# A change to a kernel

A Trainium2 kernel in Tile. Each change is traced through the code before it is run; then its result is given, and at the end why.

## The inputs

From the reference program:

~~~python
D_MODEL = 1024
BATCH = 1
SEQ = 1024
DEPTH = 2
MEM_LEN = 256
EPS = 1e-6
GLA_HEADS = 4
GLA_DV = 96
GLA_DK = 48
GLA_QK = GLA_HEADS * GLA_DK
GLA_WIDTH = GLA_HEADS * GLA_DV
GLA_GATE_RANK = 16
GLA_TAU = 16.0
GLA_CHUNK = 64
CONV_WIDTH = 256
CONV_K = 3
MLA_HEADS = 6
MLA_NOPE = 64
MLA_ROPE = 32
MLA_V = 64
MLA_Q_RANK = 256
MLA_KV_RANK = 256
MLA_WIDTH = MLA_HEADS * MLA_V
ROPE_BASE = 10000.0
Q_BLOCK = 128
D_MIX = GLA_WIDTH + CONV_WIDTH + MLA_WIDTH
MEM_HEADS = 4
MEM_HEAD_DIM = 128
MEM_INNER = MEM_HEADS * MEM_HEAD_DIM
IN_SPLITS = (GLA_QK, GLA_QK, GLA_WIDTH, GLA_GATE_RANK, GLA_WIDTH,
             CONV_WIDTH, CONV_WIDTH, CONV_WIDTH, CONV_WIDTH,
             MLA_Q_RANK, MLA_KV_RANK, MLA_ROPE, MLA_WIDTH)
IN_WIDTH = sum(IN_SPLITS)
kernel_name = 'hybrid_gla_shortconv_mla_memory_trunk'
_drawn_inputs = setup_inputs
def setup_inputs(seed: int = 0) -> dict:
    key = jax.random.key(seed)
    ks = jax.random.split(key, 24)
    f32 = jnp.float32
    def dense(k, fan_in, fan_out):
        return jax.random.normal(k, (DEPTH, fan_in, fan_out), f32) * (fan_in ** -0.5)
    def gain(k, n):
        return 1.0 + 0.02 * jax.random.normal(k, (DEPTH, n), f32)
    x = jax.random.normal(ks[0], (BATCH, SEQ, D_MODEL), f32)
    mem = jax.random.normal(ks[1], (BATCH, MEM_LEN, D_MODEL), f32)
    offset = jax.random.randint(ks[2], (BATCH, 1), 0, 1024, dtype=jnp.int32)
    positions = jnp.arange(SEQ, dtype=jnp.int32)[None, :] + offset
    return {
        'x': x,
        'mem': mem,
        'positions': positions,
        'norm_mix': gain(ks[3], D_MODEL),
        'w_in': dense(ks[4], D_MODEL, IN_WIDTH),
        'gla_w_gate': dense(ks[5], GLA_GATE_RANK, GLA_QK),
        'gla_b_gate': 0.02 * jax.random.normal(ks[6], (DEPTH, GLA_QK), f32),
        'gla_norm': gain(ks[7], GLA_DV),
        'conv_w': jax.random.normal(ks[8], (DEPTH, CONV_K, CONV_WIDTH), f32) * (CONV_K ** -0.5),
        'mla_q_norm': gain(ks[9], MLA_Q_RANK),
        'mla_w_uq': dense(ks[10], MLA_Q_RANK, MLA_HEADS * (MLA_NOPE + MLA_ROPE)),
        'mla_kv_norm': gain(ks[11], MLA_KV_RANK),
        'mla_w_ukv': dense(ks[12], MLA_KV_RANK, MLA_HEADS * (MLA_NOPE + MLA_V)),
        'w_out': dense(ks[13], D_MIX, D_MODEL),
        'norm_xattn': gain(ks[14], D_MODEL),
        'norm_mem': gain(ks[15], D_MODEL),
        'mem_wq': dense(ks[16], D_MODEL, MEM_INNER),
        'mem_wk': dense(ks[17], D_MODEL, MEM_INNER),
        'mem_wv': dense(ks[18], D_MODEL, MEM_INNER),
        'mem_wo': dense(ks[19], MEM_INNER, D_MODEL),
        'norm_final': 1.0 + 0.02 * jax.random.normal(ks[20], (D_MODEL,), f32),
    }
def setup_inputs(seed=0):
    import zlib
    import numpy as np
    out = dict(_drawn_inputs(seed))
    spreads = {}
    factors = {'gla_b_gate': 8.0,
     'gla_norm': 5.538,
     'mla_q_norm': 8.0,
     'mla_kv_norm': 8.0,
     'norm_xattn': 8.0,
     'norm_mem': 8.0,
     'norm_final': 2.95}
    for name, (base, spread) in spreads.items():
        noise = np.random.default_rng([zlib.crc32(name.encode()), seed]).standard_normal(out[name].shape)
        drawn = base * np.exp(spread * noise) if base else spread * noise
        out[name] = __import__('jax').numpy.asarray(drawn.astype(out[name].dtype))
    for name, factor in factors.items():
        out[name] = (out[name] * factor).astype(out[name].dtype)
    return out
~~~

## The kernel

This version passes the check below. Parts that the changes do not touch are left out, as marked.

~~~python
import math
from contextlib import ExitStack
import numpy as np
import concourse.bass as bass
import concourse.tile as tile
from concourse import mybir
from concourse._compat import with_exitstack
F32 = mybir.dt.float32
F32R = mybir.dt.float32r
I32 = mybir.dt.int32
U32 = mybir.dt.uint32
AF = mybir.ActivationFunctionType
ALU = mybir.AluOpType
AX = mybir.AxisListType
P = 128
D = 1024
S = 1024
NT = S // P
KT = D // P
DEPTH = 2
MEM = 256
EPS = 1e-6
DK = 48
DV = 96
CH = 64
NCHUNK = S // CH
TAU = 16.0
HEADS = 6
MHEADS = 4
SCALE = 1.0 / math.sqrt(96)
XSCALE = 1.0 / math.sqrt(128)
NWIN = 25
NEG = -1e30
def weave(*gens):
    live = [[g, n, 0.0] for g, n in gens]
    while live:
        for item in list(live):
            item[2] += item[1]
            while item[2] >= 1.0:
                item[2] -= 1.0
                try:
                    next(item[0])
                except StopIteration:
                    live.remove(item)
                    break
def chain(*gens):
    for g in gens:
        yield from g
def run(g):
    for _ in g:
        pass
BUFS = {"s": 64, "p": 8, "pt": 6, "tq": 1}
BANKS = {"mm": 2, "S": 3, "t": 2, "v": 1}
class Trunk:
    def __init__(self, ctx, tc, A, depth=DEPTH, dbg=None):
        self.tc = tc
        self.nc = tc.nc
        self.A = A
        self.depth = depth
        self.dbg = dbg or {}
        self.cp = ctx.enter_context(tc.tile_pool(name="cp", bufs=1))
        self.sp = ctx.enter_context(tc.tile_pool(name="sp", bufs=1))
        self.wp = ctx.enter_context(tc.tile_pool(name="wp", bufs=1))
        self.mp = ctx.enter_context(tc.tile_pool(name="mp", bufs=1))
        self.dp = ctx.enter_context(tc.tile_pool(name="dp", bufs=1, space=bass.MemoryType.DRAM))
        self.pp = ctx.enter_context(tc.tile_pool(name="pp", bufs=1, space=bass.MemoryType.PSUM))
    def g(self, name, dtype=F32, tag="s", shape=None):
        return self.sp.tile(shape or [P, 512], dtype, tag=tag, bufs=BUFS[tag], name=name)
    def g2(self, name, dtype=F32, tag="s"):
        return [self.g(f"{name}_{c}", dtype, tag) for c in range(2)]
    def parts(self, name):
        return self.g2(name + "_h", F32R), self.g2(name + "_l", F32R)
    def psum(self, tag, name, shape=None):
        return self.pp.tile(shape or [P, 512], F32, tag=tag, bufs=BANKS[tag], name=name)
    def small(self, name, n=4):
        return self.mp.tile([P, n], F32, tag="small", bufs=16, name=name)
    def wload(self, ap, shape, name):
        nc = self.nc
        raw = self.wp.tile(shape, F32, tag="wr", bufs=2, name=name + "_r")
        hi = self.wp.tile(shape, F32R, tag="w", bufs=6, name=name + "_h")
        lo = self.wp.tile(shape, F32R, tag="w", bufs=6, name=name + "_l")
        nc.sync.dma_start(raw, ap)
        n = shape[1]
        nc.scalar.copy(hi, raw)
        step = max(1, n // 2)
        for a in range(0, n, step):
            b = slice(a, a + step)
            self.sub(nc.gpsimd, lo[:, b], raw[:, b], hi[:, b])
        return hi, lo
    def wtile(self, ap, name, k=KT):
        hi, lo = self.wload(ap.rearrange("p (k c) -> p k c", k=k), [P, k, ap.shape[1] // k], name)
        return lambda kk: (hi[:, kk, :], lo[:, kk, :])
    def sub(self, eng, lo, src, hi):
        eng.tensor_tensor(lo, src, hi.bitcast(F32), op=ALU.subtract)
    def mul(self, eng, out, a, b):
        eng.tensor_tensor(out, a, b, op=ALU.mult)
    def split(self, hi, lo, src, g=None, eng=None):
        nc = self.nc
        eng = eng or nc.vector
        if g is None:
            nc.scalar.copy(hi, src)
            self.sub(eng, lo, src, hi)
        else:
            nc.scalar.activation(hi, src, AF.Copy, scale=g)
            nc.vector.scalar_tensor_tensor(lo, src, g, hi.bitcast(F32), op0=ALU.mult, op1=ALU.subtract)
    def setup(self):
        nc, A, cp = self.nc, self.A, self.cp
        self.ident = cp.tile([P, P], F32, name="ident")
        nc.sync.dma_start(self.ident, A["c_ident"])
        self.ones = cp.tile([P, P], F32, name="ones")
        nc.vector.memset(self.ones, 1.0)
        self.eps = cp.tile([P, 1], F32, name="eps")
        nc.vector.memset(self.eps, EPS)
        self.gains = cp.tile([P, A["gains"].shape[1]], F32, name="gains")
        nc.sync.dma_start(self.gains, A["gains"])
    def setup2(self):
        nc, A, cp = self.nc, self.A, self.cp
        self.tri = cp.tile([P, P], F32, name="tri")
        nc.sync.dma_start(self.tri, A["c_tri"])
        self.gmask = cp.tile([P, P], F32, name="gmask")
        nc.sync.dma_start(self.gmask, A["c_gmask"])
        self.cmask = cp.tile([P, 256], F32, name="cmask")
        nc.sync.dma_start(self.cmask, A["c_cmask"])
        self.dup = cp.tile([64, P], F32, name="dup")
        nc.sync.dma_start(self.dup, A["c_dup"])
        self.atb = []
        for i in range(2):
            a = cp.tile([P, 2 * P], F32, name=f"atb{i}")
            nc.gpsimd.memset(a, 0.0)
            self.atb.append(a)
        self.atn = 0
    def gain(self, l, what, i=0):
        off = GOFF[(l, what)] + i
        return self.gains[:, off : off + 1]
    def rope_args(self):
        nc, A, cp = self.nc, self.A, self.cp
        self.te = cp.tile([P, S], F32, name="te")
        self.to = cp.tile([P, S], F32, name="to")
        posi = self.g("posi", I32, "p")
        for c in range(2):
            nc.sync.dma_start(
                posi[64 * c : 64 * c + 64], A["positions"][:, c * 512 : c * 512 + 512].broadcast_to([64, 512])
            )
# ... lines 144 to 151 left out
        for inv, pieces in RED:
            e.tensor_scalar(n, ang, inv, magic, op0=ALU.mult, op1=ALU.add)
            e.tensor_scalar(n, n, -magic, 1.0, op0=ALU.add, op1=ALU.mult)
            for c in pieces:
                e.scalar_tensor_tensor(ang, n, -c, ang, op0=ALU.mult, op1=ALU.add)
        nc.scalar.activation(n, ang, AF.Abs)
        e.tensor_scalar(ang, ang, cb, cc, op0=ALU.mult, op1=ALU.add)
        e.scalar_tensor_tensor(ang, n, ca, ang, op0=ALU.mult, op1=ALU.add)
        pi = float(np.float32(math.pi))
        if pi > math.pi:
# ... lines 162 to 166 left out
    def rope_tables(self):
        nc = self.nc
        for c in range(2):
            cs = slice(c * 512, c * 512 + 512)
            src = self.ang[64 * c : 64 * c + 64]
            nc.scalar.activation(self.te[64:128, cs], src, AF.Sin)
            nc.scalar.activation(self.to[0:64, cs], src, AF.Sin)
        ins = nc.scalar.preload_act_table_set("natural_log_exp_and_others")
        self.tc.keep_in_program_order(ins)
        return ins
    def rstd_half(self, acc, out, n, name, scale=None, tag="mm"):
        nc = self.nc
        ps = self.psum(tag, f"{name}_ms")
        nc.tensor.matmul(ps, self.ones, acc, start=True, stop=True)
        nc.scalar.activation(out, ps, AF.Ln, scale=1.0 / n, bias=self.eps)
        nc.scalar.activation(out, out, AF.Exp, scale=-0.5)
        if scale is not None:
            nc.vector.tensor_scalar(out, out, scale, None, op0=ALU.mult)
    def begin_stream(self, l, what):
        self.xn = []
        self.acc = None
        self.norm_of = (l, what)
    def absorb(self, m, ht, c, name, src=None):
        nc = self.nc
        l, what = self.norm_of
        if c == 0:
            self.xn.append(self.parts(f"{name}_x{m}"))
            if m == 0:
                self.acc = self.g2(f"{name}_acc", tag="p")
        xh, xl = self.xn[m]
        s = ht if src is None else src
        self.split(xh[c], xl[c], s, self.gain(l, what, m))
        if m == 0:
            nc.scalar.activation(self.acc[c], s, AF.Square)
# ... lines 201 to 204 left out
        nc.sync.dma_start(self.hd[m][c], ht)
    def mm3(self, ps, a, b, first, last, **k):
        nc = self.nc
        nc.tensor.matmul(ps, a[0], b[0], start=first, stop=False, **k)
        nc.tensor.matmul(ps, a[0], b[1], start=False, stop=False, **k)
        nc.tensor.matmul(ps, a[1], b[0], start=False, stop=last, **k)
    def proj(self, ps, w, xs, c):
        n = len(xs)
        for k in range(n):
            xh, xl = xs[k]
            self.mm3(ps, w(k), (xh[c], xl[c]), k == 0, k == n - 1)
    def prelude(self):
        nc, A = self.nc, self.A
        self.hd = [[self.dp.tile([P, 512], F32, name=f"hd{m}_{c}") for c in range(2)] for m in range(KT)]
# ... lines 219 to 236 left out
    def mem_prelude(self):
        nc, A = self.nc, self.A
        self.memd = [self.dp.tile([P, 2, MEM], F32, name=f"memd{g}") for g in range(4)]
# ... lines 240 to 267 left out
    def win(self, l, i, name, dst, tags=("mm",)):
        nc = self.nc
        w = self.wtile(self.A["w_in"][l, i], f"win{l}_{i}")
        for c in range(2):
            ps = self.psum(tags[c % len(tags)], f"{name}_ps{c}")
            self.proj(ps, w, self.x1, c)
            nc.vector.tensor_tensor(dst(c), ps, self.R[c], op=ALU.mult)
            yield
    def silu(self, g, name):
        nc = self.nc
        tmp = self.g(name, tag="pt")
        nc.gpsimd.tensor_scalar(tmp, g, -40.0, 3e38, op0=ALU.max, op1=ALU.min)
        nc.scalar.activation(tmp, tmp, AF.Exp, scale=-1.0)
        nc.scalar.activation(tmp, tmp, AF.Ln, bias=1.0)
        nc.scalar.activation(tmp, tmp, AF.Exp, scale=-1.0)
        self.mul(nc.gpsimd, g, g, tmp)
    def gate(self, l, i, dram, name):
        gs = []
        def dst(c):
            gs.append(self.g(f"{name}_{c}", tag="pt"))
            return gs[-1]
        n = 0
        for _ in self.win(l, i, name, dst):
            self.silu(gs[n], f"{name}s_{n}")
            self.nc.sync.dma_start(dram[n], gs[n])
            n += 1
            yield
    def in_qk(self, l, p, tags=(("mm",), ("mm",))):
        self.gq[p] = self.g2(f"gq{l}_{p}")
        yield from self.win(l, 5 * p, f"gq{l}_{p}", lambda c: self.gq[p][c], tags[0])
        self.gk[p] = self.g2(f"gk{l}_{p}")
        yield from self.win(l, 5 * p + 1, f"gk{l}_{p}", lambda c: self.gk[p][c], tags[1])
# ... lines 300 to 316 left out
    def gla_front(self, l, p):
        nc = self.nc
        bias = self.gain(l, "gbias", p)
        dec = self.mp.tile([P, NCHUNK], F32, tag="dec", bufs=2, name=f"dec{l}_{p}")
        self.dec[p] = dec
        q0 = self.gq[p]
# ... lines 323 to 349 left out
    def gla_start(self, l):
        nc = self.nc
        self.dec = [None, None]
        self.wg = self.g(f"wg{l}", shape=[16, 2, P])
        nc.sync.dma_start(self.wg, self.A["w_gate"][l])
        self.glr = self.g2(f"glr{l}")
        for c in range(2):
            nc.vector.tensor_copy(self.glr[c][0:16], self.gq[0][c][0:16])
        self.kr = self.g2(f"kr{l}")
        for c in range(2):
            for dst, (q, r) in enumerate(((0, 64), (1, 0), (1, 0), (0, 64))):
                nc.sync.dma_start(self.kr[c][dst * 16 : dst * 16 + 16], self.gq[q][c][r : r + 16])
    def gla_body(self, l, p):
        nc = self.nc
        q, k, dec = self.gq[p], self.gk[p], self.dec[p]
        Q = None
        st = None
        for t in range(NT):
# ... lines 368 to 400 left out
            for n in range(2):
# ... lines 402 to 406 left out
                Qn = self.mp.tile([P, DV], F32, tag="Q", bufs=3, name=f"Q{l}_{p}_{ci}")
                if Q is None:
                    nc.vector.tensor_copy(Qn, u)
                else:
                    nc.vector.scalar_tensor_tensor(Qn, Q, dec[:, ci - 1 : ci], u, op0=ALU.mult, op1=ALU.add)
                Q = Qn
                st = self.mp.tile([P, DV], F32, tag="st", bufs=5, name=f"st{l}_{p}_{ci}")
                nc.scalar.activation(st, Q, AF.Copy, scale=dec[:, ci : ci + 1])
            o = self.psum("v", f"o{l}_{p}_{t}")
            for h in range(2):
                oc = slice(h * DV, (h + 1) * DV)
                nc.tensor.matmul(
                    o[:, oc], ab[:, h * P : (h + 1) * P], gv[:, (2 * p + h) * DV : (2 * p + h + 1) * DV],
                    start=True, stop=False, skip_group_check=True,
                )
                for n in range(2):
                    if states[n] is None:
                        continue
                    nc.tensor.matmul(
                        o[64 * n : 64 * n + 64, oc],
                        q[h][c][:, (t % 4) * P + 64 * n : (t % 4) * P + 64 * n + 64], states[n],
                        start=False, stop=True, skip_group_check=True,
                    )
            nc.scalar.copy(osb[:, t % 2, :], o[:, 0:192])
            if t % 2 == 1:
                sq = self.g(f"osq{l}_{p}_{t}", tag="p", shape=[P, 2, 192])
                self.mul(nc.gpsimd, sq, osb, osb)
                ms = self.small(f"oms{l}_{p}_{t}", 4)
                nc.vector.tensor_reduce(ms, sq.rearrange("p t (h d) -> p (t h) d", d=DV), axis=AX.X, op=ALU.add)
                nc.scalar.activation(ms, ms, AF.Ln, scale=1.0 / DV, bias=self.eps)
                nc.scalar.activation(ms, ms, AF.Exp, scale=-0.5)
                for j in range(2):
# ... lines 439 to 444 left out
                    )
                    nc.sync.dma_start(self.god[tt][:, 192 * p : 192 * p + 192], ov)
                yield
    def gla_mix(self, l):
        nc = self.nc
        for j in range(2):
            hi, lo = self.parts(f"mix{l}_{3 + j}")
            for c in range(2):
                self.split(hi[c], lo[c], self.cy[j][c], eng=nc.gpsimd)
            self.mix[3 + j] = (hi, lo)
        for c in range(2):
            go = []
            for j in range(4):
                go.append(self.g(f"go{l}_{c}_{j}", shape=[P, 384]))
                nc.sync.dma_start(go[j], self.god[4 * c + j])
            for f in range(3):
                if c == 0:
                    self.mix[f] = self.parts(f"mix{l}_{f}")
                hi, lo = self.mix[f]
                gt = self.g(f"ggl{l}_{f}_{c}", tag="p")
                nc.sync.dma_start(gt, self.ggd[f][c])
                ps = self.psum("t", f"gmps{l}_{f}_{c}")
                for j in range(4):
                    nc.tensor.transpose(ps[:, j * P : (j + 1) * P], go[j][:, f * P : (f + 1) * P], self.ident)
                nc.vector.scalar_tensor_tensor(gt, ps, self.gain(l, "gnorm", f), gt, op0=ALU.mult, op1=ALU.mult)
                self.split(hi[c], lo[c], gt, eng=nc.gpsimd)
                yield
    def conv(self, l, j):
# ... lines 473 to 479 left out
        def dst(name):
            def f(c):
                tmp[c] = self.g(f"{name}{l}_{j}_{c}", tag="pt")
                return tmp[c]
            return f
        w = [self.gain(l, "conv", 2 * k + j) for k in range(3)]
        c = 0
        for _ in self.win(l, base + 1, f"ch{l}_{j}", dst("ch")):
            self.mul(nc.gpsimd, u[c], u[c], tmp[c])
            nc.scalar.activation(y[c], u[c], AF.Copy, scale=w[2])
            for s in (1, 2):
                nc.vector.scalar_tensor_tensor(
                    y[c][:, s:], u[c][:, : 512 - s], w[2 - s], y[c][:, s:], op0=ALU.mult, op1=ALU.add
                )
                if c == 1:
                    nc.vector.scalar_tensor_tensor(
                        y[1][:, :s], u[0][:, 512 - s :], w[2 - s], y[1][:, :s], op0=ALU.mult, op1=ALU.add
                    )
            c += 1
            yield
        c = 0
        for _ in self.win(l, base + 2, f"cb{l}_{j}", dst("cb")):
            self.mul(nc.gpsimd, y[c], y[c], tmp[c])
            c += 1
            yield
        c = 0
        for _ in self.win(l, base + 3, f"cg{l}_{j}", dst("cg")):
            self.silu(tmp[c], f"cgs{l}_{j}_{c}")
            self.mul(nc.gpsimd, y[c], y[c], tmp[c])
            c += 1
            yield
    def latent(self, l, what, base):
        nc = self.nc
        raw = [self.g2(f"{what}{l}_{i}") for i in range(2)]
        acc = self.g2(f"{what}acc{l}", tag="pt")
        for i in range(2):
            c = 0
            for _ in self.win(l, base + i, f"{what}{l}_{i}", lambda c: raw[i][c]):
                if i == 0:
                    nc.scalar.activation(acc[c], raw[i][c], AF.Square)
                else:
                    sq = self.g(f"{what}sq{l}_{c}", tag="pt")
                    nc.scalar.activation(sq, raw[i][c], AF.Square)
                    nc.vector.tensor_tensor(acc[c], acc[c], sq, op=ALU.add)
                c += 1
                yield
        parts = [self.parts(f"{what}p{l}_{i}") for i in range(2)]
        setattr(self, what, parts)
        for c in range(2):
            self.rstd_half(acc[c], acc[c], 256, f"{what}{l}_{c}", tag="S")
            for i in range(2):
                hi, lo = parts[i]
                nc.vector.tensor_tensor(raw[i][c], raw[i][c], acc[c], op=ALU.mult)
                self.split(hi[c], lo[c], raw[i][c], self.gain(l, what, i))
        yield
    def krope(self, l):
        nc = self.nc
        for c in range(2):
            kr = self.kr[c]
            cs = slice(c * 512, c * 512 + 512)
            nc.vector.tensor_tensor(kr[0:64], kr[0:64], self.to[0:64, cs], op=ALU.mult)
            ps = self.psum("t", f"yps{l}_{c}")
            nc.tensor.matmul(ps, self.dup, kr[0:64], start=True, stop=True)
            yh = self.g(f"yh{l}_{c}", F32R, "pt")
            yl = self.g(f"yl{l}_{c}", F32R, "pt")
            nc.scalar.activation(yh, ps, AF.Copy, scale=SCALE)
            nc.vector.scalar_tensor_tensor(yl, ps, SCALE, yh.bitcast(F32), op0=ALU.mult, op1=ALU.subtract)
            for i, t in enumerate((yh, yl)):
                nc.sync.dma_start(self.yd[i][c], t.bitcast(F32))
            yield
    def mla_w(self, l, i):
        hi, lo = self.wload(
            self.A["w_lat"][l, i].rearrange("p (k c) -> p k c", k=2), [P, 2, 384], f"wlat{l}_{i}"
        )
        return lambda k, a, b: (hi[:, k, a:b], lo[:, k, a:b])
    def mla_v(self, l):
        nc = self.nc
        wv = self.mla_w(l, 3)
        self.V = [[None] * 4 for _ in range(3)]
        for t in range(NT):
            if t % 2 == 0:
                for p in range(3):
                    self.V[p][t // 2] = self.g(f"V{l}_{p}_{t}", F32R, shape=[P, 2, 2, P])
            ts = slice((t % 4) * P, (t % 4 + 1) * P)
            ps = self.psum("mm", f"Vps{l}_{t}")
            for k in range(2):
                a = tuple(x[t // 4][:, ts] for x in self.ckv[k])
                self.mm3(ps[:, :384], a, wv(k, 0, 384), k == 0, k == 1)
            for p in range(3):
                v = self.V[p][t // 2][:, t % 2]
                for h in range(2):
                    ho, lo = (0, 64) if h == 0 else (64, 0)
                    src = ps[:, p * P + 64 * h : p * P + 64 * h + 64]
                    nc.scalar.copy(v[:, h, ho : ho + 64], src)
                    nc.vector.tensor_tensor(
                        v[:, h, lo : lo + 64], src, v[:, h, ho : ho + 64].bitcast(F32), op=ALU.subtract
                    )
            yield
    def mla_k(self, l, p):
        nc = self.nc
        ks = [self.parts(f"k{l}_{2 * p + h}") for h in range(2)]
        for c in range(2):
            ps = self.psum("mm", f"kps{l}_{p}_{c}")
            self.proj(ps, lambda k: self.wkn(k, p * P, (p + 1) * P), self.ckv, c)
            for h in range(2):
                hs = slice(64 * h, 64 * h + 64)
                kh, kl = ks[h]
                nc.scalar.activation(kh[c][hs], ps[hs], AF.Copy, scale=SCALE)
                nc.vector.scalar_tensor_tensor(
                    kl[c][hs], ps[hs], SCALE, kh[c][hs].bitcast(F32), op0=ALU.mult, op1=ALU.subtract
                )
                ys = slice(64 - 64 * h, 128 - 64 * h)
                for i in range(2):
                    nc.gpsimd.dma_start(ks[h][i][c][ys], self.yd[i][c][ys])
            yield
        self.kp[2 * p], self.kp[2 * p + 1] = ks
    def mla_q(self, l, h):
        nc = self.nc
        qs = self.parts(f"q{l}_{h}")
        self.qp[h] = qs
        if h % 3 == 0:
            self.wuq = self.mla_w(l, h // 3)
        w = self.wuq
        j = h % 3
        tab = self.te if h % 2 == 0 else self.to
        for c in range(2):
            cs = slice(c * 512, c * 512 + 512)
            ps = self.psum("mm", f"qps{l}_{h}_{c}")
            self.proj(ps, lambda k: w(k, j * P, (j + 1) * P), self.cq, c)
            tq = self.g(f"tq{l}_{h}_{c}", tag="tq")
            nc.vector.tensor_tensor(tq, ps, tab[:, cs], op=ALU.mult)
            self.split(qs[0][c], qs[1][c], tq, eng=nc.gpsimd)
            yield
    def mla_rows(self, l, h, ip):
        nc = self.nc
        qp, kp = self.qp[h], self.kp[h]
        prob = []
        for i in (2 * ip, 2 * ip + 1):
            width = (i + 1) * P
            qs = slice((i % 4) * P, (i % 4 + 1) * P)
            a = (qp[0][i // 4][:, qs], qp[1][i // 4][:, qs])
            nb = (width + 511) // 512
            nm = self.small(f"nm{l}_{h}_{i}", 2)
            sps = []
            for b in range(nb):
                w = min(512, width - b * 512)
                ps = self.psum("S", f"s{l}_{h}_{i}_{b}")
                self.mm3(ps[:, :w], a, (kp[0][b][:, :w], kp[1][b][:, :w]), True, True)
                if b == nb - 1:
                    nc.vector.tensor_tensor(ps[:, w - P : w], ps[:, w - P : w], self.tri, op=ALU.add)
                nc.vector.tensor_reduce(nm[:, b : b + 1], ps[:, :w], axis=AX.X, op=ALU.max, negate=True)
                sps.append((ps, w))
            sm = self.small(f"sm{l}_{h}_{i}", 2)
            if nb == 2:
                nc.vector.tensor_tensor(nm[:, 0:1], nm[:, 0:1], nm[:, 1:2], op=ALU.min)
            pr = []
            for b, (ps, w) in enumerate(sps):
                x = self.g(f"p{l}_{h}_{i}_{b}", tag="p")
                nc.scalar.activation(x[:, :w], ps[:, :w], AF.Exp, bias=nm[:, 0:1], accum_out=sm[:, b : b + 1])
                pr.append(x)
            if nb == 2:
                nc.vector.tensor_tensor(sm[:, 0:1], sm[:, 0:1], sm[:, 1:2], op=ALU.add)
            nc.vector.reciprocal(sm[:, 0:1], sm[:, 0:1])
            for b, (ps, w) in enumerate(sps):
                nc.gpsimd.tensor_scalar(pr[b][:, :w], pr[b][:, :w], sm[:, 0:1], 1.0, op0=ALU.mult, op1=ALU.mult)
            prob.append(pr)
            yield
        self.prob[(h, ip)] = prob
    def mla_tail(self, l, h, ip):
        nc = self.nc
        p, hh = h // 2, h % 2
        nk = 2 * ip + 2
        prob = self.prob.pop((h, ip))
        if hh == 0:
            self.av = self.psum("v" if ip % 2 == 0 else "mm", f"av{l}_{p}_{ip}")
        av = self.av
        ac = hh * 256
        for g in range(nk // 2):
            ps = self.psum("t", f"pt{l}_{h}_{ip}_{g}")
            last = g == nk // 2 - 1
            for j in range(2):
                kt = 2 * g + j
                for qi in range(2):
                    if last and j == 1 and qi == 0:
                        continue
                    nc.tensor.transpose(
                        ps[:, j * 256 + qi * P : j * 256 + qi * P + P],
                        prob[qi][kt // 4][:, (kt % 4) * P : (kt % 4 + 1) * P],
                        self.ident,
                    )
            ph = self.g(f"ph{l}_{h}_{ip}_{g}", F32R, "pt")
            pl = self.g(f"pl{l}_{h}_{ip}_{g}", F32R, "pt")
            for a, b in ((0, 512),) if not last else ((0, 256), (384, 512)):
                self.split(ph[:, a:b], pl[:, a:b], ps[:, a:b])
            for j in range(2):
                kt = 2 * g + j
                q0 = P if (last and j == 1) else 0
                st = self.V[p][kt // 2][:, kt % 2, hh, :]
                for x, part in enumerate((ph, pl)):
                    nc.tensor.matmul(
                        av[:, ac + q0 : ac + 256], st, part[:, j * 256 + q0 : j * 256 + 256],
                        start=(kt == 0 and x == 0), stop=(kt == nk - 1 and x == 1), skip_group_check=True,
                    )
            yield
        if hh == 1:
            c, o = ip // 2, (ip % 2) * 256
            tq = self.g(f"avt{l}_{p}_{ip}", tag="tq", shape=[P, 256])
            for h2 in range(2):
                hs = slice(64 * h2, 64 * h2 + 64)
                xs = slice(64 - 64 * h2, 128 - 64 * h2)
                cols = slice(256 * h2, 256 * h2 + 256)
                nc.scalar.copy(tq[hs], av[xs, cols])
                nc.vector.tensor_tensor(tq[hs], av[hs, cols], tq[hs], op=ALU.add)
            self.mul(nc.gpsimd, tq, tq, self.mgp[c][:, o : o + 256])
            mh, ml = self.mix[5 + p]
            self.split(mh[c][:, o : o + 256], ml[c][:, o : o + 256], tq, eng=nc.gpsimd)
    def mla_pair_begin(self, l, p):
        nc = self.nc
        self.mgp = self.g2(f"mgl{l}_{p}")
        for c in range(2):
            nc.sync.dma_start(self.mgp[c], self.mgd[p][c])
        self.mix[5 + p] = self.parts(f"mix{l}_{5 + p}")
    def mla_qk(self, l, p):
        yield from self.mla_k(l, p)
        for h in (2 * p, 2 * p + 1):
            yield from self.mla_q(l, h)
    def mla(self, l):
        self.kp = [None] * HEADS
        self.qp = [None] * HEADS
        self.prob = {}
        self.wkn = self.mla_w(l, 2)
        yield from self.mla_qk(l, 0)
        units = [(2 * p + h, ip) for p in range(3) for ip in range(4) for h in range(2)]
        yield from self.mla_rows(l, *units[0])
        vg = self.mla_v(l)
        nxt = None
        for n, (h, ip) in enumerate(units):
            p = h // 2
            if n == 0:
                yield from vg
            if (h % 2, ip) == (0, 0):
                self.mla_pair_begin(l, p)
            if (h % 2, ip) == (0, 2) and p < 2:
                nxt = self.mla_qk(l, p + 1)
            if n + 1 < len(units):
                if nxt is not None and units[n + 1][0] // 2 > p:
                    yield from nxt
                    nxt = None
                yield from self.mla_rows(l, *units[n + 1])
            if nxt is not None:
                for _ in range(2):
                    if next(nxt, "end") == "end":
                        nxt = None
                        break
            yield from self.mla_tail(l, h, ip)
    def res_in(self, m, name):
        hr = self.g2(f"{name}{m}", tag="p")
        for c in range(2):
            self.nc.sync.dma_start(hr[c], self.hd[m][c])
        return hr
    def out_tile(self, m, w, xs, name, tags):
        nc = self.nc
        hr = self.res_in(m, name + "r")
        for c in range(2):
            ps = self.psum(tags[c], f"{name}_ps{m}_{c}")
            self.proj(ps, w, xs, c)
            nc.vector.tensor_tensor(hr[c], ps, hr[c], op=ALU.add)
            self.absorb(m, hr[c], c, name)
            yield
    def out_proj(self, l):
        self.begin_stream(l, "xattn")
        for m in range(KT):
            w = self.wtile(self.A["w_out"][l, m], f"wout{l}_{m}")
            yield from self.out_tile(m, w, self.mix, f"op{l}", ("mm", "S"))
    def mem_kv(self, l):
        nc = self.nc
        ng = []
        for g in range(4):
            mt = self.g(f"memTl{l}_{g}", tag="pt", shape=[P, 2, MEM])
            nc.sync.dma_start(mt, self.memd[g])
            hi = self.g(f"mnh{l}_{g}", F32R, shape=[P, 2, MEM])
            lo = self.g(f"mnl{l}_{g}", F32R, shape=[P, 2, MEM])
            for j in range(2):
                k = 2 * g + j
                self.split(hi[:, j], lo[:, j], mt[:, j], self.gain(l, "mem", k), eng=nc.gpsimd)
                ng.append((hi[:, j], lo[:, j]))
        yield
        self.mk, self.mv = [], []
        for h in range(MHEADS):
            w = self.wtile(self.A["w_mem"][l, h], f"wk{l}_{h}")
            ps = self.psum("mm", f"mkps{l}_{h}")
            for k in range(KT):
                self.mm3(ps[:, :MEM], w(k), ng[k], k == 0, k == KT - 1)
            mk = self.g(f"mk{l}_{h}", F32R, shape=[P, 2, MEM])
            self.split(mk[:, 0], mk[:, 1], ps[:, :MEM])
            self.mk.append((mk[:, 0], mk[:, 1]))
            yield
        pss = [self.psum("mm", f"mvps{l}_{t}") for t in range(2)]
        for g in range(4):
            w = self.wtile(self.A["w_mem"][l, 4 + g], f"wvm{l}_{g}", k=2)
            for t in range(2):
                ts = slice(t * P, (t + 1) * P)
                for j in range(2):
                    k = 2 * g + j
                    self.mm3(pss[t], (ng[k][0][:, ts], ng[k][1][:, ts]), w(j), k == 0, k == KT - 1)
            yield
        for t in range(2):
            mv = (self.g(f"mvh{l}_{t}", F32R), self.g(f"mvl{l}_{t}", F32R))
            self.split(mv[0], mv[1], pss[t])
            self.mv.append(mv)
        yield
    def x_q(self, l, h):
        nc = self.nc
        w = self.wtile(self.A["w_mem"][l, 8 + h], f"wq{l}_{h}")
        qs = self.parts(f"xq{l}_{h}")
        self.xq[h] = qs
        for c in range(2):
            ps = self.psum("mm", f"xqps{l}_{h}_{c}")
            self.proj(ps, w, self.x2, c)
            tq = self.g(f"xtq{l}_{h}_{c}", tag="tq")
            nc.vector.tensor_tensor(tq, ps, self.R[c], op=ALU.mult)
            self.split(qs[0][c], qs[1][c], tq, eng=nc.gpsimd)
            yield
    def x_rows(self, l, h, c, tp):
        nc = self.nc
        qp = self.xq[h]
        ps = self.psum("S", f"xs{l}_{h}_{c}_{tp}")
        for j in range(2):
            qs = slice((tp * 2 + j) * P, (tp * 2 + j + 1) * P)
            self.mm3(ps[:, j * MEM : (j + 1) * MEM], (qp[0][c][:, qs], qp[1][c][:, qs]), self.mk[h], True, True)
        nm = self.small(f"xnm{l}_{h}_{c}_{tp}", 2)
        sm = self.small(f"xsm{l}_{h}_{c}_{tp}", 2)
        nc.vector.tensor_reduce(nm, ps.rearrange("p (j m) -> p j m", j=2), axis=AX.X, op=ALU.max, negate=True)
        pr = self.g(f"xp{l}_{h}_{c}_{tp}", tag="p", shape=[P, 2, MEM])
        for j in range(2):
            nc.scalar.activation(
# ... lines 816 to 818 left out
        for j in range(2):
            nc.gpsimd.tensor_scalar(pr[:, j], pr[:, j], sm[:, j : j + 1], 1.0, op0=ALU.mult, op1=ALU.mult)
        self.prob[(h, c, tp)] = pr
        yield
    def x_tail(self, l, h, c, tp):
        nc = self.nc
        pr = self.prob.pop((h, c, tp))
        pt = self.psum("t", f"xpt{l}_{h}_{c}_{tp}")
        for kt in range(2):
            for j in range(2):
                nc.tensor.transpose(
                    pt[:, kt * 256 + j * P : kt * 256 + j * P + P], pr[:, j, kt * P : (kt + 1) * P], self.ident
                )
        ph = self.g(f"xph{l}_{h}_{c}_{tp}", F32R, "pt")
        pl = self.g(f"xpl{l}_{h}_{c}_{tp}", F32R, "pt")
        self.split(ph, pl, pt)
        if tp == 0:
            self.av = self.psum("v", f"xav{l}_{h}_{c}")
        hs = slice(h * P, (h + 1) * P)
        for kt in range(2):
            ks = slice(kt * 256, kt * 256 + 256)
            self.mm3(
                self.av[:, tp * 256 : tp * 256 + 256], (self.mv[kt][0][:, hs], self.mv[kt][1][:, hs]),
# ... lines 842 to 862 left out
    def x_out(self, l):
        self.begin_stream(l + 1, "mix")
        for m in range(KT):
            if m % 2 == 0:
                hi, lo = self.wload(
                    self.A["w_mem"][l, 12 + m // 2].rearrange("p (k c) -> p k c", k=8), [P, 8, P], f"wo{l}_{m}"
                )
            w = lambda k: (hi[:, (m % 2) * 4 + k, :], lo[:, (m % 2) * 4 + k, :])
            yield from self.out_tile(m, w, self.ot, f"xo{l}", ("mm", "S"))
    def x_final(self, l, out):
        nc = self.nc
        hs = []
# ... lines 875 to 922 left out
    def dump(self, key):
        if key in self.dbg:
            for m in range(KT):
                for c in range(2):
                    self.nc.sync.dma_start(
                        self.dbg[key][m * P : (m + 1) * P, c * 512 : c * 512 + 512], self.hd[m][c]
                    )
    def dram(self, name, n, shape):
        return [self.dp.tile(shape, F32, name=f"{name}{i}") for i in range(n)]
# ... lines 932 to 936 left out
        self.yd = [self.dram(f"yd{i}_", 2, [P, 512]) for i in range(2)]
# ... lines 938 to 993 left out
@with_exitstack
def tile_trunk(ctx: ExitStack, tc: tile.TileContext, A, out, depth=DEPTH, dbg=None):
    Trunk(ctx, tc, A, depth, dbg).go(out)
def _gain_layout():
    off, n = {}, 0
    for l in range(DEPTH):
        for what, k in (
            ("mix", 8), ("xattn", 8), ("mem", 8), ("cq", 2), ("ckv", 2),
            ("conv", 6), ("gbias", 2), ("gqs", 2), ("gnorm", 3),
        ):
            off[(l, what)] = n
            n += k
    off["rope"] = n
    n += 4
    return off, n
GOFF, NGAIN = _gain_layout()
def _reduction():
    def pieces(c, bits, count):
        out = []
        for i in range(count - 1):
            e = math.floor(math.log2(c)) - bits + 1
            p = math.floor(c / 2.0**e) * 2.0**e
            out.append(p)
            c -= p
        out.append(float(np.float32(c)))
        return out
    from fractions import Fraction
    two_pi_hi = 2 * math.pi
    steps = []
    big = two_pi_hi * 4096
    steps.append((float(np.float32(1 / big)), pieces(big, 6, 7)))
    steps.append((float(np.float32(1 / two_pi_hi)), pieces(two_pi_hi, 11, 4)))
    return steps
RED = _reduction()
def _columns():
# ... lines 1029 to 1037 left out
    slots = {("gq", 0): o["glr"], ("gq", 1): o["kr"][:16], ("gq", 2): o["kr"][16:]}
    tiles = []
    for p in range(2):
        for w in ("gq", "gk"):
            cols = []
            for h in (2 * p, 2 * p + 1):
                cols += slots.get((w, h), z16) + o[w][h * DK : (h + 1) * DK]
            tiles.append(cols)
        if p == 0:
            tiles += [o["gv"][j * P : (j + 1) * P] for j in range(3)]
    tiles += [o["ggate"][j * P : (j + 1) * P] for j in range(3)]
    for j in range(2):
        for w in ("cc", "ch", "cb", "cgate"):
            tiles.append(o[w][j * P : (j + 1) * P])
    for w in ("cq", "ckv", "mgate"):
        for j in range(len(o[w]) // P):
            tiles.append(o[w][j * P : (j + 1) * P])
    return tiles
def _take(w, cols):
    cols = np.asarray(cols)
    out = np.zeros((w.shape[0], len(cols)), w.dtype)
    out[:, cols >= 0] = w[:, cols[cols >= 0]]
    return out
def _ktile(w):
    k, n = w.shape
    return w.reshape(k // P, P, n).transpose(1, 0, 2).reshape(P, -1)
def layout(i):
    f = lambda n: np.asarray(i[n])
    tiles = _columns()
# ... lines 1067 to 1074 left out
    for l in range(DEPTH):
        q = []
        for h in range(HEADS):
            c = list(range(h * 96, h * 96 + 96))
            nope, x1, x2 = c[:64], c[64:80], c[80:96]
            q += nope + x1 + x2 + x2 + x1 if h % 2 == 0 else x1 + x2 + x2 + x1 + nope
        kn = [h * 128 + d for h in range(HEADS) for d in range(64)]
        v = [h * 128 + 64 + d for h in range(HEADS) for d in range(64)]
        lat.append(
            np.stack([_ktile(uq[l][:, q[:384]]), _ktile(uq[l][:, q[384:]]), _ktile(ukv[l][:, kn]), _ktile(ukv[l][:, v])])
        )
# ... lines 1086 to 1089 left out
    for l in range(DEPTH):
# ... lines 1091 to 1094 left out
        if l < DEPTH - 1:
            for m in range(0, KT, 2):
                b.append(np.concatenate([_ktile(w[:, (m + j) * P : (m + j + 1) * P]) for j in range(2)], axis=1))
        else:
            for nh in range(2):
                for g in range(2):
                    b.append(_ktile(w[g * 256 : (g + 1) * 256, nh * 512 : (nh + 1) * 512]))
        mem.append(np.stack(b))
    a["w_mem"] = np.stack(mem)
    wg = f("gla_w_gate")
# ... lines 1105 to 1115 left out
    for l in range(DEPTH):
        def put(what, cols):
            o = GOFF[(l, what)]
            g[:, o : o + cols.shape[1]] = cols
        put("mix", f("norm_mix")[l].reshape(8, P).T)
        put("xattn", f("norm_xattn")[l].reshape(8, P).T)
        put("mem", f("norm_mem")[l].reshape(8, P).T)
        put("cq", f("mla_q_norm")[l].reshape(2, P).T)
        put("ckv", f("mla_kv_norm")[l].reshape(2, P).T)
        put("conv", f("conv_w")[l].reshape(6, P).T)
        put("gbias", gb[l].T)
        put("gqs", qs)
        put("gnorm", np.concatenate([f("gla_norm")[l]] * 4).reshape(3, P).T)
    inv = (1.0 / (np.float32(10000.0) ** (np.arange(0, 32, 2, dtype=np.float32) / np.float32(32)))).astype(np.float32)
    ro = GOFF["rope"]
    for base in (0, 64):
        for r in range(64):
            p = base + r
            g[p, ro] = inv[r % 16]
            if r < 32:
                g[p, ro + 1 : ro + 4] = (-1.0, 0.0, np.float32(math.pi / 2))
            else:
                g[p, ro + 1 : ro + 4] = (0.0, -1.0 if r < 48 else 1.0, 0.0)
    a["gains"] = g
    a["x"] = f("x")[0]
    a["mem"] = f("mem")[0]
    a["positions"] = f("positions")
    a["norm_final"] = f("norm_final").reshape(1, D)
    a["c_ident"] = np.eye(P, dtype=np.float32)
    t = np.arange(P)
    a["c_tri"] = np.where(t[None, :] <= t[:, None], 0.0, NEG).astype(np.float32)
    same = (t[:, None] // CH == t[None, :] // CH) & (t[:, None] <= t[None, :])
    a["c_gmask"] = same.astype(np.float32)
    cm = np.ones((P, 256), np.float32)
    cm[:, ::CH] = 0.0
    a["c_cmask"] = cm
    dup = np.zeros((64, P), np.float32)
    for r in range(64):
        dup[r, r % 32 :: 32] = 1.0
    a["c_dup"] = dup
    return {n: np.ascontiguousarray(v) for n, v in a.items()}
def kernel(**inputs):
    import concourse.bacc as bacc
    from concourse.bass_utils import run_bass_kernel_spmd
    nc = bacc.Bacc("TRN2", target_bir_lowering=False, num_devices=1)
    arrays, A = {}, {}
    for name, v in layout(inputs).items():
        arrays[f"in_{name}"] = v
        A[name] = nc.dram_tensor(f"in_{name}", v.shape, mybir.dt.from_np(v.dtype), kind="ExternalInput").ap()
    out = nc.dram_tensor("out_0", (S, D), F32, kind="ExternalOutput").ap()
    with tile.TileContext(nc) as tc:
        tile_trunk(tc, A, out)
    r = run_bass_kernel_spmd(nc, [arrays], core_ids=[0])
    return r.results[0]["out_0"].reshape(1, S, D)
~~~

## The check

Each version is built for the chip and then run in the instruction-level simulator with its race detector on. The run must end, and the outputs must be finite and agree with the reference within bounds. A version can fail by a data race, a semaphore race, a deadlock, NaN or inf, wrong values, a read of memory that it has not written, or a refusal by the build. The simulator fills memory that was never written with NaN and refuses most reads of bytes that still belong to an earlier tile. Tile gives a tile its slot at its first write; tiles of one tag take their slots in the order in which the code first writes them, while other ready work may be reordered; a deadlock over slots is found when the kernel is built.

## Change 1, to the kernel above

~~~diff
--- before.py
+++ after.py
@@ -49,7 +49,7 @@
 def run(g):
     for _ in g:
         pass
-BUFS = {"s": 64, "p": 8, "pt": 6, "tq": 1}
+BUFS = {"s": 64, "p": 9, "pt": 4, "tq": 1}
 BANKS = {"mm": 2, "S": 3, "t": 2, "v": 1}
 class Trunk:
     def __init__(self, ctx, tc, A, depth=DEPTH, dbg=None):
@@ -555,25 +555,15 @@
     def mla_v(self, l):
         nc = self.nc
         wv = self.mla_w(l, 3)
-        self.V = [[None] * 4 for _ in range(3)]
+        self.V = []
         for t in range(NT):
-            if t % 2 == 0:
-                for p in range(3):
-                    self.V[p][t // 2] = self.g(f"V{l}_{p}_{t}", F32R, shape=[P, 2, 2, P])
             ts = slice((t % 4) * P, (t % 4 + 1) * P)
             ps = self.psum("mm", f"Vps{l}_{t}")
             for k in range(2):
                 a = tuple(x[t // 4][:, ts] for x in self.ckv[k])
                 self.mm3(ps[:, :384], a, wv(k, 0, 384), k == 0, k == 1)
-            for p in range(3):
-                v = self.V[p][t // 2][:, t % 2]
-                for h in range(2):
-                    ho, lo = (0, 64) if h == 0 else (64, 0)
-                    src = ps[:, p * P + 64 * h : p * P + 64 * h + 64]
-                    nc.scalar.copy(v[:, h, ho : ho + 64], src)
-                    nc.vector.tensor_tensor(
-                        v[:, h, lo : lo + 64], src, v[:, h, ho : ho + 64].bitcast(F32), op=ALU.subtract
-                    )
+            self.V.append(self.g(f"V{l}_{t}", shape=[P, 384]))
+            nc.scalar.copy(self.V[t], ps[:, :384])
             yield
     def mla_k(self, l, p):
         nc = self.nc
@@ -590,7 +580,7 @@
                 )
                 ys = slice(64 - 64 * h, 128 - 64 * h)
                 for i in range(2):
-                    nc.gpsimd.dma_start(ks[h][i][c][ys], self.yd[i][c][ys])
+                    nc.sync.dma_start(ks[h][i][c][ys].bitcast(F32), self.yd[i][c][ys])
             yield
         self.kp[2 * p], self.kp[2 * p + 1] = ks
     def mla_q(self, l, h):
@@ -652,8 +642,10 @@
         prob = self.prob.pop((h, ip))
         if hh == 0:
             self.av = self.psum("v" if ip % 2 == 0 else "mm", f"av{l}_{p}_{ip}")
-        av = self.av
         ac = hh * 256
+        av = self.av[:, ac : ac + 256]
+        own = slice(64 * hh, 64 * hh + 64)
+        other = slice(64 - 64 * hh, 128 - 64 * hh)
         for g in range(nk // 2):
             ps = self.psum("t", f"pt{l}_{h}_{ip}_{g}")
             last = g == nk // 2 - 1
@@ -667,29 +659,31 @@
                         prob[qi][kt // 4][:, (kt % 4) * P : (kt % 4 + 1) * P],
                         self.ident,
                     )
-            ph = self.g(f"ph{l}_{h}_{ip}_{g}", F32R, "pt")
-            pl = self.g(f"pl{l}_{h}_{ip}_{g}", F32R, "pt")
+            pt = self.g(f"ph{l}_{h}_{ip}_{g}", tag="pt")
             for a, b in ((0, 512),) if not last else ((0, 256), (384, 512)):
-                self.split(ph[:, a:b], pl[:, a:b], ps[:, a:b])
+                if (g + ip) % 2 == 0:
+                    nc.scalar.copy(pt[:, a:b], ps[:, a:b])
+                else:
+                    nc.vector.tensor_copy(pt[:, a:b], ps[:, a:b])
             for j in range(2):
                 kt = 2 * g + j
                 q0 = P if (last and j == 1) else 0
-                st = self.V[p][kt // 2][:, kt % 2, hh, :]
-                for x, part in enumerate((ph, pl)):
-                    nc.tensor.matmul(
-                        av[:, ac + q0 : ac + 256], st, part[:, j * 256 + q0 : j * 256 + 256],
-                        start=(kt == 0 and x == 0), stop=(kt == nk - 1 and x == 1), skip_group_check=True,
-                    )
-            yield
+                nc.tensor.matmul(
+                    av[own if j == 0 else other, q0:256], self.V[kt][:, 64 * h : 64 * h + 64],
+                    pt[:, j * 256 + q0 : j * 256 + 256],
+                    start=(g == 0), stop=last, skip_group_check=True,
+                )
+            yield
+        if hh == 0:
+            self.tq = self.mp.tile([P, 256], F32, tag="avt", bufs=2, name=f"avt{l}_{p}_{ip}")
+        tq = self.tq
+        a = P if ip == 0 else 0
+        if a:
+            nc.scalar.copy(tq[own, :a], av[own, :a])
+        nc.scalar.copy(tq[own, a:], av[other, a:])
+        nc.vector.tensor_tensor(tq[own, a:], av[own, a:], tq[own, a:], op=ALU.add)
         if hh == 1:
             c, o = ip // 2, (ip % 2) * 256
-            tq = self.g(f"avt{l}_{p}_{ip}", tag="tq", shape=[P, 256])
-            for h2 in range(2):
-                hs = slice(64 * h2, 64 * h2 + 64)
-                xs = slice(64 - 64 * h2, 128 - 64 * h2)
-                cols = slice(256 * h2, 256 * h2 + 256)
-                nc.scalar.copy(tq[hs], av[xs, cols])
-                nc.vector.tensor_tensor(tq[hs], av[hs, cols], tq[hs], op=ALU.add)
             self.mul(nc.gpsimd, tq, tq, self.mgp[c][:, o : o + 256])
             mh, ml = self.mix[5 + p]
             self.split(mh[c][:, o : o + 256], ml[c][:, o : o + 256], tq, eng=nc.gpsimd)
@@ -1163,7 +1157,7 @@
         arrays[f"in_{name}"] = v
         A[name] = nc.dram_tensor(f"in_{name}", v.shape, mybir.dt.from_np(v.dtype), kind="ExternalInput").ap()
     out = nc.dram_tensor("out_0", (S, D), F32, kind="ExternalOutput").ap()
-    with tile.TileContext(nc) as tc:
+    with tile.TileContext(nc, schedule_with_timeline_sim=True) as tc:
         tile_trunk(tc, A, out)
     r = run_bass_kernel_spmd(nc, [arrays], core_ids=[0])
     return r.results[0]["out_0"].reshape(1, S, D)
~~~

### Trace

1. The diff, hunk by hunk.
 - `BUFS`: tag "p" goes from 8 to 9 slots, and "pt" from 6 to 4. "s" and "tq" are unchanged.
 - `mla_v`: twelve F32R tiles `[P, 2, 2, P]` holding hi/lo halves become eight F32 tiles `[P, 384]`, tag "s".
 - `mla_k`: the four copies from `yd` per `c` move from the gpsimd queue to the sync queue, with the destination bitcast to F32.
 - `mla_tail`: `av` becomes a 256-column view of the bank. One F32 tile `pt` replaces `ph`/`pl`. Each key tile gets one M=64 matmul into `own` or `other` partitions. `av` is read out per head into a new `mp` tag "avt", `[P, 256]`, 2 slots.
 - `kernel`: `schedule_with_timeline_sim=True` is passed.

2. Space. In `sp` a slot is 512 × 4 = 2048 B per partition. The slot count goes from 64+8+6+1 = 79 to 64+9+4+1 = 78, a saving of 2048 B. The new "avt" costs 2 × 256 × 4 = 2048 B. The net is 0 bytes. "s" keeps its 2048 B maximum through other tiles, and a V tile is 1536 B. The fit is that of the version that passes.

3. Can 4 "pt" slots deadlock? The danger is a fifth tile first written while four earlier ones still have accessors later in code order.
 - `conv` and `gate` make one tile per trip and a `silu` temporary. They finish with both inside one resumption, so two are live.
 - `latent` keeps `acc[0]`, `acc[1]` across yields, and `sq` dies in its own trip, so three are live. With a woven `gate` or `conv` trip it is two held plus two transient, which is four.
 - `krope` holds `yh`, `yl`; `x_tail` holds `ph`, `pl`; each pair is used up inside its resumption.
 - `mem_kv`'s `mt` is done with after its two splits.
 - `mla_tail` now uses one per `g` instead of two.

 Two `latent` generators woven at once would hold four and ask for a fifth. How they are combined is in left-out lines of `layers`. Some "pt" uses may also sit in the hidden parts of `gla_front` and `gla_body`. The printed lines show at most four, and the remainder stays open as a risk.

4. "s" and "p". V needs 8 slots where it needed 12, with the same lifetime through the last tail. "p" gains one slot. Neither can become tighter.

5. V contents. `kernel`-side column order is `v = [h * 128 + 64 + d for h in range(HEADS) for d in range(64)]`, so column 64h+d belongs to head h. `self.V[kt][:, 64 * h : 64 * h + 64]` uses the global `h` (0 to 5), and for h=5 that is 320:384. `nc.scalar.copy(self.V[t], ps[:, :384])` writes all of it. In `mla`, `yield from vg` runs at n=0 before the first tail, so all eight tiles exist.

6. Output legality. `st` is [128, 64] F32, the moving operand is [128, 256] or [128, 128] F32, and the output is 64 partitions starting at 0 or 64. The Trainium skill's page on TensorE puts column tiles at output start partitions 0/32/64/96, and K=128 keeps all rows in one row tile. Both operands are F32, so there is no mixed fp32/fp32r pair. Two column tiles in one bank on disjoint partitions are allowed.

7. Written-bits, ip=0, hh=0: nk=2, one trip, `last` true.
 - j=0 writes av[0:64, 0:256] with start.
 - j=1 has q0=128 and writes av[64:128, 128:256] with start.

 Would the second start erase the first group? The skill's PSUM page limits a start's clearing to the bank × the quadrants written. These are quadrants 0–1 and 2–3, so they are independent. av[64:128, 0:128] is unwritten. The readout has `a = P if ip == 0 else 0`: columns 0:128 come from `own` alone, and only 128:256 reads `other`. No unwritten read occurs.

8. Middle trip, ip=1: nk=4, g=0,1.
 - g=0 starts both halves over 256 columns (kt=0 own, kt=1 other).
 - g=1 accumulates kt=2 into own[0:256] and kt=3 into other[128:256].

 Causality agrees: query tile 2 does not see key tile 3. The readout adds both halves over all columns. Last, ip=3: g=0..3, even kt in own, odd in other, start only at g=0. The sum over kt=0..7 is right.

9. hh=1. Its start matmuls clear bits in the whole bank, including the quadrants holding hh=0's columns. By then hh=0's groups are complete, and clearing leaves data in place. Hh=0's columns have also been given their readout earlier in code order. Its matmuls write the same tile's bank that ScalarE and VectorE read; Tile orders same-bank accesses of two engines within a tensor, so no bank conflict follows.

10. `pt` contents. For `last`, ranges (0,256) and (384,512) are copied. The skipped transpose is j=1, qi=0, columns 256:384, and the j=1 matmul then reads 384:512. Nothing unwritten is read. Both copy engines may read PSUM and write SBUF.

11. `tq`. hh=0 writes rows 0:64, hh=1 rows 64:128, each over all 256 columns (ip=0: `[:a]` plus `[a:]`). The gpsimd `mul` reads the tile only at hh=1. `units` places h even directly before h odd for one ip, so one tile is live and 2 slots suffice. `copy(tq[own, a:], av[other, a:])` shifts by 64 partitions, as the removed readout did in the same form. The VectorE add has one PSUM and one SBUF input, both starting at `own`, within the rule of one PSUM tensor input.

12. `mla_k`. Why was the old copy on gpsimd? A float32r destination counts as a cast, and the skill's DMA page ties casts to SWDGE. With `.bitcast(F32)` source and destination are both F32, so the sync queue is legal. Are the bits already rounded? `krope` stores `yh`, `yl`, which were written as F32R, through `t.bitcast(F32)`, so the bytes are valid fp32r values. The halves written by compute (`hs`) and by DMA (`ys`) are disjoint. Tile follows the DRAM tile `yd` from store to load. Whether a builder check wants every writer of an fp32r matmul operand typed F32R is something the Trainium skill does not say, so this remains a risk.

13. Precision. V and the probabilities now go through F32 matmuls without hi/lo splitting; nothing loses accuracy against the old scheme, whose second half recovered it.

14. The scheduler flag changes ordering only in ways Tile still tracks; its acceptance rests on the builder, unseen.

15. Weighing. No certain fault was found. Possible faults are, first, a build refusal over the bitcast F32 write into F32R operands, and second, a slot deadlock from "pt"=4 through left-out code. The riskiest new access is the read of `av[other]` for ip=0, closed by `a = P if ip == 0 else 0`. The forecast is a pass.

Verdict before the run: it passes the check (chance of passing: 66 in 100).

### Result

The version passed the check.

## Why change 1 passed

A near version deadlocked:

~~~text
DeadlockException: Deadlock detected!
Tile tq0_2_0_3491 (needed by I-3492, InstTensorTensor from kernel.py::600) is waiting for a slot of tag 'tq' of pool 'sp' (bufs=1); all of that tag's slots are held by avt0_0_2_3433.
Tile wout0_1_h_4964 (needed by I-4967, InstTensorCopy from kernel.py::84) is waiting for a slot of tag 'w' of pool 'wp' (bufs=6); all of that tag's slots are held by wlat0_1_h_3587, wlat0_1_l_3588, wlat0_2_h_2919, wlat0_2_l_2920, wout0_0_h_4887, wout0_0_l_4888.
Tile wout0_3_r_5121 (needed by I-5124, InstDMACopy from kernel.py::82) is waiting for a slot of tag 'wr' of pool 'wp' (bufs=2); all of that tag's slots are held by wout0_1_r_4963, wout0_2_r_5042.
[cut]
~~~

From that version to this one:

~~~diff
--- before.py
+++ after.py
@@ -50,5 +50,5 @@
     for _ in g:
         pass
-BUFS = {"s": 64, "p": 10, "pt": 4, "tq": 1}
+BUFS = {"s": 64, "p": 9, "pt": 4, "tq": 1}
 BANKS = {"mm": 2, "S": 3, "t": 2, "v": 1}
 class Trunk:
@@ -676,5 +676,5 @@
             yield
         if hh == 0:
-            self.tq = self.g(f"avt{l}_{p}_{ip}", tag="tq", shape=[P, 256])
+            self.tq = self.mp.tile([P, 256], F32, tag="avt", bufs=2, name=f"avt{l}_{p}_{ip}")
         tq = self.tq
         a = P if ip == 0 else 0
~~~

The weak point is the lifetime of the per-head result in `mla_tail`. In the passing kernel it was created, used and finished at `hh == 1`, inside one resumption. Change 1 writes it at `hh == 0` and finishes it one unit later, and `mla` runs `next(nxt, "end")` between those two tails. On p=0, ip=2 the first two steps of `nxt` are `mla_k`. The next two, before the h=1 tail, are `mla_q` for head 2, which needs a "tq" tile.

The near version put the result in "tq", which has one slot. The message shows this: `tq0_2_0` waits and `avt0_0_2` holds the slot.

What keeps the holder from finishing is likely the order of tag "s". The last reader of `avt0_0_2`, the split into `mix[5 + p]` for c=1, makes that tile's first write. It comes in code order after the first writes of head 2's `qs`, which need `tq0_2_0`. The message does not print this link; the waits on "w" and "wr" are likely downstream.

`self.tq = self.mp.tile([P, 256], F32, tag="avt", bufs=2, ...)` breaks the cycle: `mla_q` shares no slot with the held tile. The deciding rule, first writes of one tag in code order, is the check's stated rule.

On a chip. No chip run of this version is shown, and a pass in the simulator leaves that open.

The trace in hindsight. The forecast was right, but its reasons close the real risk only in part. Step 11 decided it: it read `avt` as its own tag and found "one tile is live and 2 slots suffice", which holds. It did not ask why the tile left "tq", and no step ran `mla_q`'s work between the h=0 and h=1 tails at ip=2.

Step 4 is false in part. The old `V[p]` tiles were read only by the tails of pair p, so only four were still live during pair 2, while all eight new tiles stay live to the last tail. Tag "s" is therefore tighter there, against "Neither can become tighter"; the pass shows only that its 64 slots still suffice. 

Steps 3 and 14 left hidden lines and the builder open; step 12 left the typing of the bitcast write open. The pass settles those for this build: 4 "pt" slots suffice, and the scheduler flag and the F32 write into F32R tiles are accepted. Step 13's accuracy claim was a judgement; the run shows only agreement within bounds.

To carry over. When a change makes a tile live across a generator's resumptions, list every tile of the same tag that interleaved generators first write in that span. If the tag's slots cannot hold them all, check whether the older tile's last reader needs something ordered behind the waiting one.
